# Start-up input loading: per-tile completion semaphores for x, the order of the first loads, and where the engines wait for the constants

A Trainium2 kernel in raw Bass, reviewed for correctness before it was run.

## The reference

~~~python
import jax, jax.numpy as jnp
from jax import lax
import numpy as np
D_MODEL = 1024
BATCH = 1
SEQ = 1024
DEPTH = 1
CHUNK = 64
HEAD_DIM = 64
ATT_HEADS = (D_MODEL // 2) // HEAD_DIM
ATT_KV_HEADS = ATT_HEADS // 4
ATT_GROUP = ATT_HEADS // ATT_KV_HEADS
WINDOW = 128
WINDOW_CHUNKS = WINDOW // CHUNK
RWKV_HEADS = (D_MODEL // 2) // HEAD_DIM
ATT_WIDTH = ATT_HEADS * HEAD_DIM
KV_WIDTH = ATT_KV_HEADS * HEAD_DIM
RWKV_WIDTH = RWKV_HEADS * HEAD_DIM
MIX_WIDTH = ATT_WIDTH + RWKV_WIDTH
DECAY_LORA = 64
AAA_LORA = 64
GATE_LORA = 128
ATT_PROJ = ATT_WIDTH + 2 * KV_WIDTH
RWKV_PROJ = 3 * RWKV_WIDTH + DECAY_LORA + AAA_LORA + GATE_LORA
IN_PROJ = ATT_PROJ + RWKV_PROJ
ATT_SPLITS = [ATT_WIDTH, ATT_WIDTH + KV_WIDTH]
RWKV_SPLITS = [RWKV_WIDTH, 2 * RWKV_WIDTH, 3 * RWKV_WIDTH,
               3 * RWKV_WIDTH + DECAY_LORA, 3 * RWKV_WIDTH + DECAY_LORA + AAA_LORA]
D_FF = 2816
CONV_WIDTH = 3
NORM_EPS = 1e-6
GN_EPS = HEAD_DIM * 1e-5
kernel_name = "hymba_swa_sink_rwkv7_convglu_sandwich"
def rms_norm(x, gain):
    xf = x.astype(jnp.float32)
    xf = xf * lax.rsqrt(jnp.mean(xf * xf, axis=-1, keepdims=True) + NORM_EPS)
    return (xf * gain.astype(jnp.float32)).astype(x.dtype)
def alibi_slopes(n):
    return jnp.exp2(-8.0 * jnp.arange(1, n + 1, dtype=jnp.float32) / n)
def sink_window_attention(q, k, v, sinks):
    b, s, _ = q.shape
    nc = s // CHUNK
    band = WINDOW_CHUNKS * CHUNK
    pad = (WINDOW_CHUNKS - 1) * CHUNK
    qb = q.reshape(b, nc, CHUNK, ATT_KV_HEADS, ATT_GROUP, HEAD_DIM)
    def band_of(t):
        tp = jnp.pad(t, ((0, 0), (pad, 0), (0, 0)))
        parts = [tp[:, w * CHUNK: w * CHUNK + s].reshape(b, nc, CHUNK, ATT_KV_HEADS, HEAD_DIM)
                 for w in range(WINDOW_CHUNKS)]
        return jnp.concatenate(parts, axis=2)
    kb, vb = band_of(k), band_of(v)
    scores = jnp.einsum('bcqkgd,bcskd->bckgqs', qb, kb).astype(jnp.float32) * (HEAD_DIM ** -0.5)
    qi = jnp.arange(CHUNK)[:, None]
    kj = jnp.arange(band)[None, :]
    dist = jnp.abs(qi + pad - kj).astype(jnp.float32)
    slopes = alibi_slopes(ATT_HEADS).reshape(ATT_KV_HEADS, ATT_GROUP)
    scores = scores - slopes[None, None, :, :, None, None] * dist
    key_chunk = jnp.arange(nc)[:, None] - (WINDOW_CHUNKS - 1) + jnp.arange(band)[None, :] // CHUNK
    valid = (key_chunk >= 0)[None, :, None, None, None, :]
    scores = jnp.where(valid, scores, -jnp.inf)
    sink = sinks.astype(jnp.float32).reshape(ATT_KV_HEADS, ATT_GROUP)[None, None, :, :, None, None]
    m = jnp.maximum(jnp.max(scores, axis=-1, keepdims=True), sink)
    e = jnp.exp(scores - m)
    probs = e / (jnp.sum(e, axis=-1, keepdims=True) + jnp.exp(sink - m))
    out = jnp.einsum('bckgqs,bcskd->bcqkgd', probs.astype(v.dtype), vb)
    return out.reshape(b, s, ATT_WIDTH)
def wkv7_scan(r, decay, k, v, kk, a):
    b, s, h, d = r.shape
    def step(state, inp):
        r_t, w_t, k_t, v_t, kk_t, a_t = inp
        sa = jnp.einsum('bhvk,bhk->bhv', state, -kk_t)
        state = (state * w_t[:, :, None, :]
                 + sa[..., None] * (kk_t * a_t)[:, :, None, :]
                 + v_t[..., None] * k_t[:, :, None, :])
        return state, jnp.einsum('bhvk,bhk->bhv', state, r_t)
    xs = tuple(jnp.moveaxis(t, 1, 0) for t in (r, decay, k, v, kk, a))
    s0 = jnp.zeros((b, h, d, d), jnp.float32)
    _, ys = lax.scan(step, s0, xs)
    return jnp.moveaxis(ys, 0, 1)
def rwkv7_time_mix(p, mu, w0, w_w2, a0, w_a2, w_g2, k_k, k_a, r_k, ln_w, ln_b):
    b, s, _ = p.shape
    f32 = jnp.float32
    prev = jnp.pad(p[:, :-1], ((0, 0), (1, 0), (0, 0)))
    p = p + (prev - p) * mu
    r, k, v, wd, ad, gd = jnp.split(p, RWKV_SPLITS, axis=-1)
    w = -jax.nn.softplus(-(w0 + jnp.tanh(wd) @ w_w2)) - 0.5
    a = jax.nn.sigmoid(a0 + ad @ w_a2)
    g = jax.nn.sigmoid(gd) @ w_g2
    heads = lambda t: t.astype(f32).reshape(b, s, RWKV_HEADS, HEAD_DIM)
    r, k, v, w, a = heads(r), heads(k), heads(v), heads(w), heads(a)
    kk = k * k_k.astype(f32).reshape(RWKV_HEADS, HEAD_DIM)
    kk = kk / jnp.maximum(jnp.sqrt(jnp.sum(kk * kk, axis=-1, keepdims=True)), 1e-12)
    k = k * (1.0 + (a - 1.0) * k_a.astype(f32).reshape(RWKV_HEADS, HEAD_DIM))
    decay = jnp.exp(-jnp.exp(w))
    y = wkv7_scan(r, decay, k, v, kk, a)
    mean = jnp.mean(y, axis=-1, keepdims=True)
    var = jnp.mean(jnp.square(y - mean), axis=-1, keepdims=True)
    yn = ((y - mean) * lax.rsqrt(var + GN_EPS)).reshape(b, s, RWKV_WIDTH)
    yn = yn * ln_w.astype(f32) + ln_b.astype(f32)
    bonus = jnp.sum(r * k * r_k.astype(f32), axis=-1, keepdims=True) * v
    out = (yn + bonus.reshape(b, s, RWKV_WIDTH)) * g.astype(f32)
    return out.astype(p.dtype)
def conv_glu_ffn(x, w_up, conv_w, conv_b, w_down):
    u = x @ w_up
    u = lax.conv_general_dilated(
        u, conv_w[:, None, :], window_strides=(1,), padding=[(CONV_WIDTH - 1, 0)],
        dimension_numbers=('NWC', 'WIO', 'NWC'), feature_group_count=u.shape[-1]) + conv_b
    gate, val = jnp.split(u, 2, axis=-1)
    return (jax.nn.gelu(gate, approximate=True) * val) @ w_down
def setup_inputs(seed: int = 0) -> dict:
    key = jax.random.key(seed)
    ks = jax.random.split(key, 24)
    L = DEPTH
    nrm = lambda k, shape, scale: jax.random.normal(k, shape, jnp.float32) * scale
    gain = lambda k, n: 1.0 + nrm(k, (L, n), 0.02)
    return {
        "x": nrm(ks[0], (BATCH, SEQ, D_MODEL), 1.0),
        "norm_mix_pre": gain(ks[1], D_MODEL),
        "w_in": nrm(ks[2], (L, D_MODEL, IN_PROJ), D_MODEL ** -0.5),
        "attn_sinks": nrm(ks[3], (L, ATT_HEADS), 0.5),
        "rwkv_mu": jax.random.uniform(ks[4], (L, RWKV_PROJ), jnp.float32, 0.0, 1.0),
        "rwkv_w0": jax.random.uniform(ks[5], (L, RWKV_WIDTH), jnp.float32, -5.0, 1.0),
        "rwkv_w_w2": nrm(ks[6], (L, DECAY_LORA, RWKV_WIDTH), DECAY_LORA ** -0.5),
        "rwkv_a0": nrm(ks[7], (L, RWKV_WIDTH), 0.1),
        "rwkv_w_a2": nrm(ks[8], (L, AAA_LORA, RWKV_WIDTH), AAA_LORA ** -0.5),
        "rwkv_w_g2": nrm(ks[9], (L, GATE_LORA, RWKV_WIDTH), GATE_LORA ** -0.5),
        "rwkv_k_k": 0.85 + nrm(ks[10], (L, RWKV_WIDTH), 0.05),
        "rwkv_k_a": 1.0 + nrm(ks[11], (L, RWKV_WIDTH), 0.05),
        "rwkv_r_k": nrm(ks[12], (L, RWKV_HEADS, HEAD_DIM), 0.1),
        "rwkv_ln_w": gain(ks[13], RWKV_WIDTH),
        "rwkv_ln_b": nrm(ks[14], (L, RWKV_WIDTH), 0.01),
        "w_out": nrm(ks[15], (L, MIX_WIDTH, D_MODEL), MIX_WIDTH ** -0.5),
        "norm_mix_post": gain(ks[16], D_MODEL),
        "norm_ffn_pre": gain(ks[17], D_MODEL),
        "ffn_w_up": nrm(ks[18], (L, D_MODEL, 2 * D_FF), D_MODEL ** -0.5),
        "ffn_conv_w": nrm(ks[19], (L, CONV_WIDTH, 2 * D_FF), CONV_WIDTH ** -0.5),
        "ffn_conv_b": nrm(ks[20], (L, 2 * D_FF), 0.01),
        "ffn_w_down": nrm(ks[21], (L, D_FF, D_MODEL), D_FF ** -0.5),
        "norm_ffn_post": gain(ks[22], D_MODEL),
    }
def reference(x, norm_mix_pre, w_in, attn_sinks, rwkv_mu, rwkv_w0, rwkv_w_w2, rwkv_a0,
              rwkv_w_a2, rwkv_w_g2, rwkv_k_k, rwkv_k_a, rwkv_r_k, rwkv_ln_w, rwkv_ln_b,
              w_out, norm_mix_post, norm_ffn_pre, ffn_w_up, ffn_conv_w, ffn_conv_b,
              ffn_w_down, norm_ffn_post):
    h = x
    for l in range(DEPTH):
        xn = rms_norm(h, norm_mix_pre[l])
        p = xn @ w_in[l]
        q, k, v = jnp.split(p[..., :ATT_PROJ], ATT_SPLITS, axis=-1)
        y_att = sink_window_attention(q, k, v, attn_sinks[l])
        y_rwkv = rwkv7_time_mix(p[..., ATT_PROJ:], rwkv_mu[l], rwkv_w0[l], rwkv_w_w2[l],
                                rwkv_a0[l], rwkv_w_a2[l], rwkv_w_g2[l], rwkv_k_k[l],
                                rwkv_k_a[l], rwkv_r_k[l], rwkv_ln_w[l], rwkv_ln_b[l])
        mix = jnp.concatenate([y_att, y_rwkv], axis=-1) @ w_out[l]
        h = h + rms_norm(mix, norm_mix_post[l])
        f = conv_glu_ffn(rms_norm(h, norm_ffn_pre[l]), ffn_w_up[l], ffn_conv_w[l],
                         ffn_conv_b[l], ffn_w_down[l])
        h = h + rms_norm(f, norm_ffn_post[l])
    return h
_drawn_inputs = setup_inputs
def setup_inputs(seed=0):
    import zlib
    import numpy as np
    out = dict(_drawn_inputs(seed))
    spreads = {}
    factors = {'attn_sinks': 3.284,
     'rwkv_ln_w': 3.805,
     'rwkv_ln_b': 7.996,
     'norm_mix_post': 3.477,
     'norm_ffn_pre': 3.439,
     'ffn_conv_b': 6.858,
     'norm_ffn_post': 4.904}
    for name, (base, spread) in spreads.items():
        noise = np.random.default_rng([zlib.crc32(name.encode()), seed]).standard_normal(out[name].shape)
        drawn = base * np.exp(spread * noise) if base else spread * noise
        out[name] = __import__('jax').numpy.asarray(drawn.astype(out[name].dtype))
    for name, factor in factors.items():
        out[name] = (out[name] * factor).astype(out[name].dtype)
    return out
~~~

## The kernel before

This version passed the check below.

Parts that the change does not touch are left out, as marked.

~~~python
from contextlib import ExitStack
import numpy as np
import concourse.bass as bass
from concourse import mybir
P = 128
D, SEQ, HALF, FF = 1024, 1024, 512, 2816
HALVES, NT = SEQ // HALF, HALF // P
KT = D // P
CH, HD, HEADS, NP = 64, 64, 8, 4
PJ = FF // P
WIN = 3 * CH
LEVELS = (1, 2, 4, 8, 16, 32)
RAWS, SPLITS = 4, 2
DECAY = float(np.exp(-0.5))
EPS, GN_EPS = 1e-6, HD * 1e-5
ATT = 768
HID = 1e30
F32, F32R = mybir.dt.float32, mybir.dt.float32r
ALU, ACT, AX = mybir.AluOpType, mybir.ActivationFunctionType, mybir.AxisListType.X
MU, W0, A0, KK_, KA, CW, CB, RK = 0, 14, 18, 22, 26, 30, 30 + 6 * PJ, 30 + 8 * PJ
NPAR = RK + 8
TURNS = [f"a{i}" for i in range(NT)] + [f"y{i}" for i in range(NT)]
class Steps:
    def __init__(self, sem, names, base, times):
        assert len(set(names)) == len(names)
        self.sem, self.names, self.base, self.times, self.at = sem, names, base, times, 0
    def after(self, name, it=0):
        return self.base + self.names.index(name) + 1 + it * len(self.names)
# ... lines 29 to 133 left out
def build(nc, a, out):
    with ExitStack() as ctx:
        def sem(name):
            return ctx.enter_context(nc.semaphore(name))
# ... lines 138 to 146 left out
        bank = [ctx.enter_context(nc.psum_tensor(f"bank{b}", [P, 512], F32)) for b in range(8)]
        par = sb("par", [P, NPAR])
        cst = sb("cst", [P, 128 * 10 + 32 + 8])
        ident, lower, upper, uppeq = (cst[:, 128 * n:128 * n + 128] for n in range(4))
        level = [cst[:, 512 + 128 * n:640 + 128 * n] for n in range(6)]
        ones8 = cst[:, 1280:1312].rearrange("p (a b) -> p a b", a=NP)
        sink = cst[:, 1312:1320]
        H = [sb(f"H{n}", [P, NP, HD]) for n in range(2)]
        HW = sb("HW", [P, NP, HD])
# ... lines 156 to 173 left out
        L = sb("L", [P, NT, 512])
# ... lines 175 to 204 left out
        G, MKA, MRB, MRK = (sb(n, [P, 2, NP, P]) for n in ("G", "MKA", "MRB", "MRK"))
# ... lines 206 to 209 left out
        X1, U, TAT = (sb(n, [P, 512]) for n in ("X1", "U", "TAT"))
        kw = sb("kw", [P, WIN])
        cursor[0] = max(cursor[0], endB)
        gyn, gsq, gb, lnw, lnb = (sb(n, [P, 512]) for n in ("gyn", "gsq", "gb", "lnw", "lnb"))
        gt = sb("gt", [P, P])
        E, Ei = (sb(n, [P, 512]) for n in ("E", "Ei"))
        endD = cursor[0]
        endD = cursor[0]
        cursor[0] = free
        ghi = sb("ghi", [P, PJ, HALF], F32R)
        glo = sb("glo", [P, PJ, HALF], F32R)
        hres = sb("hres", [P, NT, D])
        fo_at = cursor[0]
        cr = [[sb(f"cr{n}{m}", [P, 2 + HALF]) for m in range(2)] for n in range(2)]
        cc = [[sb(f"cc{n}{m}", [P, HALF]) for m in range(2)] for n in range(2)]
        gl = sb("gl", [P, HALF])
        endF = cursor[0]
        xt_at = free
        xn = nc.alloc_sbuf_tensor_at("s_xn", [P, NT, D], F32, offset=xt_at)
        jk = nc.alloc_sbuf_tensor_at("s_jk", [P, D], F32, offset=xhi_at + KT * HALF * 4)
        gain2 = nc.alloc_sbuf_tensor_at("s_gain2", [P, D], F32, offset=xt_at + 4096 * NT)
        pj = nc.alloc_sbuf_tensor_at("s_pj", [P, D], F32, offset=fo_at)
        fj = nc.alloc_sbuf_tensor_at("s_fj", [P, D], F32, offset=xt_at)
        xr, fo = (nc.alloc_sbuf_tensor_at(f"s_{n}", [P, NT, D], F32, offset=fo_at) for n in ("xr", "fo"))
        assert max(endB, endD, endF, cursor[0]) <= nc.sbuf_usable_end
        sems = {e: sem(f"{e}_steps") for e in ("pe", "act", "vec", "pool")}
        const_in, mix_in = sem("const_in"), sem("mix_in")
        w_in_ = [sem(f"w_raw{n}") for n in range(RAWS)]
        x_in, gain_in, h_in, y_out = sem("x_in"), sem("gain_in"), sem("h_in"), sem("y_out")
        halves, order = plan(sems)
        pe_steps, act_steps, vec_steps, pool_steps = (sems[n] for n in ("pe", "act", "vec", "pool"))
        def after(hf, phase, eng, name, it=0):
            return halves[hf][phase][eng].after(name, it)
        def tile_pass(ph, t):
            return t - 1 if ph == "mix" else 0
        def tile_counts(hf, ph, t):
            def done(eng, name):
                return after(hf, ph, eng, name, tile_pass(ph, t))
            def last(eng, name):
                if ph == "mix_first":
                    return halves[hf][ph][eng].base
                return after(hf, "mix", eng, name, tile_pass("mix", t - 1))
            return done, last
        class Pass:
            def __init__(self, hf, ph, it=0):
                self.steps, self.it = halves[hf][ph]["vec"], it
                self.step = self.steps.step
            def after(self, name):
                return self.steps.after(name, self.it)
        def begin(e, hf, phase, me):
            steps = halves[hf][phase]
            if hf or phase != "norm":
                e.wait_ge(pe_steps, steps["pe"].base)
                e.wait_ge(act_steps, steps["act"].base)
            e.wait_ge(vec_steps, steps["vec"].base)
            e.wait_ge(pool_steps, steps["pool"].base)
        w1 = a["w_in"].rearrange("(k p) n -> p k n", p=P)
# ... lines 267 to 269 left out
        UNITS = {"rkv": (4, 3), "lora": (4, 1), "q": (4, 1), "out": (8, 1), "up": (4, PJ // 2), "down0": (11, 1), "down1": (11, 1)}
# ... lines 271 to 292 left out
                return None
            stream = list(UNITS)
            before = stream[stream.index(ph) - 1]
            return hf - (ph == "rkv"), before, last_in(before, u, ring), UNITS[before][1] - 1
        def hi_done(hf, ph, u, it):
            if u >= SPLITS:
                return after(hf, ph, "act", f"s{u - SPLITS}", it)
            if not (isinstance(it, int) and it == 0):
                return after(hf, ph, "act", f"s{u + 2}", it - 1)
            where, name, last = {"rkv": ("norm", u, 0), "lora": ("rkv", u + 2, 2), "q": ("lora", u + 2, 0),
                                 "out": ("gate", u, 0), "up": ("out", u + 6, 0),
                                 "down0": ("up", u + 2, PJ // 2 - 1), "down1": ("down0", u + 9, 0)}[ph]
            if ph == "rkv" and hf:
                return after(hf - 1, "down1", "act", f"s{u + 9}")
            return after(hf, where, "act", f"s{name}", last)
        def split_hi(e, hf, ph, u, it, st, name):
            e.wait_ge(w_in_[u % RAWS], landed(hf, ph, u, it))
            used = slot_before(hf, ph, u, it, SPLITS)
            if used:
                e.wait_ge(pe_steps, after(used[0], used[1], "pe", f"u{used[2]}", used[3]))
            e.activation(whi[u % SPLITS][:], raw[u % RAWS][:], ACT.Copy).then_inc(act_steps, st.step(name))
        def split_lo(e, hf, ph, u, it):
            e.wait_ge(act_steps, hi_done(hf, ph, u, it))
            e.tensor_tensor(wlo[u % SPLITS][:], raw[u % RAWS][:], whi[u % SPLITS][:].bitcast(F32),
                            ALU.subtract).then_inc(pool_steps, halves[hf][ph]["pool"].step(f"u{u}"))
        block = ctx.enter_context(nc.Block())
        @block.sync
        def _(e):
            for dst, src in ((par, "par"), (cst, "cst")):
                e.dma_start(dst[:], a[src]).then_inc(const_in, 16)
            def load(hf, ph, u, it, src, dst=None):
                used = slot_before(hf, ph, u, it, RAWS)
                if used:
                    e.wait_ge(pool_steps, after(used[0], used[1], "pool", f"u{used[2]}", used[3]))
                slot = raw[u % RAWS][:] if dst is None else dst
                e.dma_start(slot, src).then_inc(w_in_[u % RAWS], 16)
            r3 = [raw[s][:].rearrange("p (k n) -> p k n", k=KT) for s in range(RAWS)]
            r2 = [raw[s][:].rearrange("p (k n) -> p k n", k=2) for s in range(RAWS)]
            xrow = a["x"].rearrange("(t p) d -> p t d", p=P)
            yrow = out.rearrange("(t p) d -> p t d", p=P)
            def x_tiles(hf):
                for i in range(NT):
                    e.dma_start(xr[:, i, :], xrow[:, hf * NT + i, :]).then_inc(x_in, 16)
                e.dma_start(gain[:], a["g_mix_pre"]).then_inc(gain_in, 16)
            def first_units(hf):
                for u in range(4):
                    load(hf, "rkv", u, 0, w1[:, :, ATT + P * u:ATT + P * u + P], r3[u])
            x_tiles(0)
            first_units(0)
            for hf in range(HALVES):
                for dst, src in ((spread, "spread"), (edge, "edge"), (table, "alibi" if hf else "first"),
                                 (chunks, "chunks"), (lora, "lora"), (wg2, "wg2")):
                    e.dma_start(dst[:], a[src]).then_inc(mix_in, 16)
                with e.Fori(1, 3) as g:
                    for u in range(4):
                        load(hf, "rkv", u, g, w1[:, :, bass.ds(g * 512 + (ATT + P * u), P)], r3[u])
                before = halves[hf - 1]["last"] if hf else halves[hf]["norm"]
                e.wait_ge(pe_steps, before["pe"].end())
                e.wait_ge(act_steps, before["act"].end())
                e.wait_ge(vec_steps, before["vec"].end())
                for dst, src in ((lnw, "ln_w"), (lnb, "ln_b")):
                    e.dma_start(dst[:], a[src]).then_inc(mix_in, 16)
                for u, c in enumerate((2304, 2432, 512, 640)):
                    load(hf, "lora", u, 0, w1[:, :, c:c + P], r3[u])
                for u in range(4):
                    load(hf, "q", u, 0, w1[:, :, HD * u:HD * u + HD], r3[u][:, :, 0:HD])
                    e.dma_start(r3[u][:, :, HD:P], w1[:, :, 256 + HD * u:320 + HD * u]).then_inc(w_in_[u], 16)
                e.wait_ge(act_steps, after(hf, "mix_end", "act", "Y"))
                e.wait_ge(vec_steps, after(hf, "mix_end", "vec", "Hb"))
                e.wait_ge(sems["pe"], halves[hf]["mix_end"]["pe"].end())
                e.dma_start(gain[:], a["g_mix_post"]).then_inc(gain_in, 16)
                for u in range(8):
                    if u == 6:
                        e.wait_ge(pe_steps, halves[hf]["gate"]["pe"].end())
                        e.wait_ge(act_steps, halves[hf]["gate"]["act"].end())
                        e.wait_ge(vec_steps, halves[hf]["gate"]["vec"].end())
                        e.wait_ge(pool_steps, halves[hf]["gate"]["pool"].end())
                        for i in range(NT):
                            e.dma_start(hres[:, i, :], xrow[:, hf * NT + i, :]).then_inc(h_in, 16)
                        e.dma_start(gain2[:], a["g_ffn_pre"]).then_inc(h_in, 16)
                    n, k = u // 4, 2 * (u % 4)
                    c = slice(512 * n, 512 * n + 512)
# ... lines 375 to 381 left out
                for n in range(2):
                    for u in range(11):
# ... lines 384 to 387 left out
                        if u == 5 and n == 1:
                            e.wait_ge(vec_steps, halves[hf]["down0"]["vec"].end())
                            e.dma_start(gain[:], a["g_ffn_post"]).then_inc(gain_in, 16)
                        load(hf, f"down{n}", u, 0, wd[:, 2 * u:2 * u + 2, 512 * n:512 * n + 512], r2[u % RAWS])
                if hf + 1 < HALVES:
                    first_units(hf + 1)
                    e.wait_ge(pe_steps, halves[hf]["down1"]["pe"].end())
                for i in range(NT):
                    e.wait_ge(vec_steps, after(hf, "last", "vec", f"y{i}"))
                    e.dma_start(yrow[:, hf * NT + i, :], hres[:, i, :]).then_inc(y_out, 16)
            e.wait_ge(y_out, 16 * NT * HALVES)
        @block.tensor
        def _(e):
            e.wait_ge(const_in, 32)
            def turn(hf, ph, name, dst, pieces):
                for n, src in enumerate(pieces):
                    m = e.transpose(dst[:, P * n:P * n + P], src, ident)
                m.then_inc(pe_steps, halves[hf][ph]["pe"].step(name))
            def norm_tile(hf, ph, i, src):
                e.wait_ge(vec_steps, after(hf, ph, "vec", f"xs{i}"))
                for b in range(2):
                    if i >= 2:
                        e.wait_ge(vec_steps, after(hf, ph, "vec", f"lo{i - 2}_{b}"))
                    turn(hf, ph, f"tr{i}_{b}", bank[2 * (i % 2) + b], [src[:, i, P * k:P * k + P] for k in range(4 * b, 4 * b + 4)])
            def columns(hf, ph, u, it, dst):
                e.wait_ge(pool_steps, after(hf, ph, "pool", f"u{u}", it))
# ... lines 414 to 455 left out
            def mix_tile(hf, ph, t):
# ... lines 457 to 590 left out
                for p in range(NP):
                    m = e.matmul(bank[7][:, 2 * p:2 * p + 2], RKp[:, P * p:P * p + P],
                                 par[:, RK + 2 * p:RK + 2 * p + 2], start=p == 0, stop=p == 3,
                                 skip_group_check=True)
                m.then_inc(pe_steps, st.step("bonus"))
# ... lines 596 to 640 left out
            for hf in range(HALVES):
                if hf == 0:
                    begin(e, hf, "norm", "pe")
                    for i in range(NT):
                        norm_tile(hf, "norm", i, xr)
                    e.wait_ge(vec_steps, after(hf, "norm", "vec", "lo3_1"))
                else:
# ... lines 648 to 672 left out
                        e.wait_ge(vec_steps, after(hf, "gate", "vec", f"lo_a{i}"))
                    if name == "y3":
                        e.wait_ge(pool_steps, after(hf, "gate", "pool", "gg"))
                    turn(hf, "gate", f"tr_{name}", bank[i], [(rows_y if n >= NT else rows_a)[:, i, P * k:P * k + P] for k in range(4)])
                begin(e, hf, "out", "pe")
                for u in range(8):
                    n = u // 4
                    rows(hf, "out", u, 0, xhi, xlo, 2 * (u % 4), bank[4 * n:4 * n + 4], 0, KT - 1)
                for i in range(NT):
                    norm_tile(hf, "post", i, xn)
                begin(e, hf, "up", "pe")
                with e.Fori(0, PJ // 2) as g:
                    for u in range(4):
                        e.wait_ge(act_steps, after(hf, "up", "act", f"e{'gv'[u % 2]}{u // 2}", g - 1))
                        columns(hf, "up", u, g, bank[u])
                e.wait_ge(vec_steps, after(hf, "up", "vec", "lo1", PJ // 2 - 2))
                for n in range(2):
                    if n:
                        e.wait_ge(act_steps, after(hf, "down0", "act", "f1"))
                        e.wait_ge(vec_steps, after(hf, "down0", "vec", "f3"))
                    for u in range(11):
                        if u == 10 and n == 0:
                            e.wait_ge(vec_steps, after(hf, "up", "vec", "lo1", PJ // 2 - 1))
                        if n == 0 and hf + 1 < HALVES and 5 <= u < 9:
                            norm_tile(hf, "down0", u - 5, xr)
                        rows(hf, f"down{n}", u, 0, ghi, glo, 2 * u, bank[4:8], 0, PJ - 1)
        @block.scalar
        def _(e):
            e.wait_ge(const_in, 32)
            def square(hf, ph, i, src, junk=jk):
                if i:
                    e.wait_ge(act_steps, after(hf, ph, "act", f"sq{i - 1}"))
                e.activation(junk[:], src[:, i, :], ACT.Square, accum_out=small[:, i:i + 1]).then_inc(act_steps, halves[hf][ph]["act"].step(f"sq{i}"))
            def root(hf, ph):
                e.wait_ge(vec_steps, after(hf, ph, "vec", "ms"))
                e.activation(small[:, 8:12], small[:, 4:8], ACT.Sqrt).then_inc(act_steps, halves[hf][ph]["act"].step("root"))
            def columns_hi(hf, ph, i):
                for b in range(2):
                    e.wait_ge(pe_steps, after(hf, ph, "pe", f"tr{i}_{b}"))
                    e.activation(xhi[:, 4 * b:4 * b + 4, P * i:P * i + P],
                                 bank[2 * (i % 2) + b][:].rearrange("p (k n) -> p k n", k=4), ACT.Copy).then_inc(act_steps, halves[hf][ph]["act"].step(f"hi{i}_{b}"))
            def ready(hf, ph, t, between=None):
                st = halves[hf][ph]["act"]
                before, shifted = (gyn, gsq) if ph == "prep" else (Lp, Ep)
                def tile(x):
                    return x[:, bass.ds(t, 1), :].rearrange("p a d -> p (a d)")
                it = tile_pass(ph, t - 1)
                if ph != "prep":
                    e.wait_ge(vec_steps, after(hf, ph, "vec", "wend", it))
                    e.wait_ge(pool_steps, tile_counts(hf, ph, t - 1)[1]("pool", "BP"))
                e.activation(E[:], tile(L), ACT.Exp, scale=-DECAY).then_inc(act_steps, st.step("E"))
                e.activation(Ei[:], tile(L), ACT.Exp, scale=DECAY).then_inc(act_steps, st.step("Ei"))
                e.wait_ge(vec_steps, after(hf, ph, "vec", "Lp", it))
                e.activation(shifted[:], before[:], ACT.Exp, scale=-DECAY).then_inc(act_steps, st.step("Ep"))
                if between:
                    between()
                    e.wait_ge(act_steps, after(hf, "prep", "act", "e3"))
                e.activation(qs[:], tile(qT).rearrange("p (j n) -> p j n", j=NP), ACT.Copy, scale=HD ** -0.5).then_inc(act_steps, st.step("qs"))
                e.activation(kw[:], kT[:, bass.ds(t * P + CH, WIN)], ACT.Copy).then_inc(act_steps, st.step("kw"))
            def mix_tile(hf, ph, t):
                st = halves[hf][ph]["act"]
                done, last = tile_counts(hf, ph, t)
                def act(name, dst, src, fn=ACT.Copy, **kw):
                    e.activation(dst, src, fn, **kw).then_inc(act_steps, st.step(name))
                def tile(x):
                    return x[:, bass.ds(t, 1), :].rearrange("p a d -> p (a d)")
# ... lines 739 to 772 left out
                for h in range(4, 8):
                    ex(h)
                e.wait_ge(vec_steps, done("vec", "sd"))
                act("esink", den8[:, 4, :], den8[:, 2, :], ACT.Exp)
                pt(0)
                T(4)
                if ph != "mix_first":
                    e.wait_ge(vec_steps, done("vec", "gvar"))
                    act("groot", den8[:, 7, :], den8[:, 6, :], ACT.Sqrt)
                pt(1)
                T(5)
                out_of("X1", X1[:], bank[1][:], "X1")
                pt(2)
                pt(3)
                out_of("TAT", TAT[:], bank[5][:], "TAT")
                for c in range(2):
                    cs, nm = slice(CH * c, CH * c + CH), "ab"[c]
                    for odd in range(2):
                        out_of(f"U{nm}{odd}", parity(U[cs, :], odd), parity_bank(ub[odd][cs, :]), "UA" + nm)
                    if c == 0 and ph != "mix_end":
                        ready(hf, ph, t + 1)
                e.wait_ge(pe_steps, done("pe", "YU"))
                for odd, nm in enumerate(("Y0", "Y")):
                    act(nm, parity(tile(rows_y), odd), parity_bank(yb[odd]))
            for hf in range(HALVES):
                if hf == 0:
                    begin(e, hf, "norm", "act")
                    for i in range(NT):
                        e.wait_ge(x_in, 16 * NT)
                        square(hf, "norm", i, xr)
                    root(hf, "norm")
                    for i in range(NT):
                        columns_hi(hf, "norm", i)
                    for u in range(2):
                        split_hi(e, hf, "rkv", u, 0, halves[hf]["norm"]["act"], f"s{u}")
                st = halves[hf]["rkv"]["act"]
                def project(g, last):
                    for n in range(4):
                        if n < 2:
                            split_hi(e, hf, "rkv", n + 2, g, st, f"s{n}")
                        elif last:
                            split_hi(e, hf, "lora", n - 2, 0, st, f"s{n}")
                        else:
                            split_hi(e, hf, "rkv", n - 2, g + 1, st, f"s{n}")
                        e.wait_ge(y_out, 16 * NT * hf) if hf and n == 0 else None
                        e.wait_ge(pe_steps, after(hf, "rkv", "pe", f"u{n}", g))
                        e.wait_ge(vec_steps, after(hf, "rkv", "vec", f"c{n - 2}" if n >= 2 else f"c{n + 2}", g if n >= 2 else g - 1))
                        e.activation(shr[n % 2][:, 1:1 + HALF], bank[n][:], ACT.Copy).then_inc(act_steps, st.step(f"e{n}"))
                with e.Fori(0, 2) as g:
                    project(g, False)
                project(2, True)
                st = halves[hf]["lora"]["act"]
                dst = [shr[0][:, 1:1 + HALF], shr[1][:, 1:1 + HALF], kT[:, P:P + HALF], vT[:]]
                def squares(p):
                    k_p = rkv[:, 1, :, P * p:P * p + P]
                    e.activation(sq[p][:].rearrange("p (t n) -> p t n", t=NT), k_p, ACT.Square,
                                 scale=par[:, KK_ + p:KK_ + p + 1]).then_inc(act_steps, st.step(f"sq{p}"))
                for n in range(4):
                    if n < 2:
                        split_hi(e, hf, "lora", n + 2, 0, st, f"s{n}")
                        e.wait_ge(vec_steps, after(hf, "rkv", "vec", f"c{n + 2}", 2))
                    else:
                        split_hi(e, hf, "q", n - 2, 0, st, f"s{n}")
                    if n == 3:
# ... lines 837 to 849 left out
                for p in range(NP):
                    for nm, dst_, off, b in (("w", sig, W0, 4), ("a", av, A0, 5)):
                        e.wait_ge(pe_steps, after(hf, "q", "pe", f"{nm}{p}"))
                        e.activation(dst_[:, :, P * p:P * p + P],
                                     bank[b][:].rearrange("p (t n) -> p t n", t=NT), ACT.Sigmoid,
                                     bias=par[:, off + p:off + p + 1]).then_inc(act_steps, st.step(f"{nm}_{p}"))
                    if p == 0:
                        e.wait_ge(pe_steps, after(hf, "q", "pe", "vt"))
# ... lines 858 to 932 left out
                        if u < 2:
                            split_hi(e, hf, "up", u + 2, g, st, f"s{u}")
                        elif last:
                            split_hi(e, hf, "down0", u - 2, 0, st, f"s{u}")
                        else:
                            split_hi(e, hf, "up", u - 2, g + 1, st, f"s{u}")
                        e.wait_ge(pe_steps, after(hf, "up", "pe", f"u{u}", g))
                        e.wait_ge(vec_steps, after(hf, "up", "vec", f"k{k}{n}", g - 1))
                        e.activation(cr[n][m][:, 2:2 + HALF], bank[u][:], ACT.Copy).then_inc(act_steps, st.step(f"e{k}{n}"))
                        if m:
                            e.wait_ge(vec_steps, after(hf, "up", "vec", f"0g{n}", g))
                            e.wait_ge(vec_steps, after(hf, "up", "vec", f"m{1 - n}", g if n else g - 1))
                            e.activation(gl[:], cc[n][0][:], ACT.Gelu_apprx_tanh).then_inc(act_steps, st.step(f"ge{n}"))
                with e.Fori(0, PJ // 2 - 1) as g:
                    hidden(g, False)
                hidden(PJ // 2 - 1, True)
                for n in range(2):
                    ph = f"down{n}"
                    st = halves[hf][ph]["act"]
                    for u in range(11):
                        if u < 9:
                            split_hi(e, hf, ph, u + 2, 0, st, f"s{u}")
                        elif n == 0:
                            split_hi(e, hf, "down1", u - 9, 0, st, f"s{u}")
                        elif hf + 1 < HALVES:
                            split_hi(e, hf + 1, "rkv", u - 9, 0, st, f"s{u}")
                        if n == 0 and hf + 1 < HALVES:
                            if u in (2, 3):
                                e.wait_ge(x_in, 16 * NT * (hf + 2))
                                e.wait_ge(pe_steps, halves[hf]["up"]["pe"].end())
                                square(hf, ph, 2 * u - 4, xr)
                                square(hf, ph, 2 * u - 3, xr)
                            elif u == NT:
                                root(hf, ph)
                            elif 0 <= u - NT - 1 < NT:
                                columns_hi(hf, ph, u - NT - 1)
                    e.wait_ge(pe_steps, after(hf, ph, "pe", "u10"))
                    for i in range(2):
                        e.activation(fo[:, i, 512 * n:512 * n + 512], bank[4 + i][:], ACT.Copy).then_inc(act_steps, st.step(f"f{i}"))
                begin(e, hf, "last", "act")
                for i in range(NT):
                    square(hf, "last", i, fo, fj)
                root(hf, "last")
        @block.vector
        def _(e):
            for n, cell in enumerate((shcar[:], cvcar[:], vA[:, 0, :], H[0][:])):
                e.memset(cell, 0.0).then_inc(sems["vec"], 1)
            e.wait_ge(const_in, 32)
            def rstd(v, hf, ph):
                e.wait_ge(act_steps, after(hf, ph, "act", "sq3"))
                e.tensor_scalar(small[:, 4:8], small[:, 0:4], 1.0 / D, EPS, ALU.mult, ALU.add).then_inc(vec_steps, v.step("ms"))
                e.wait_ge(act_steps, after(hf, ph, "act", "root"))
                e.reciprocal(small[:, 12:16], small[:, 8:12]).then_inc(vec_steps, v.step("rstd"))
                e.wait_ge(vec_steps, v.after("rstd"))
            def columns_lo(v, hf, ph, i):
                for b in range(2):
                    e.wait_ge(act_steps, after(hf, ph, "act", f"hi{i}_{b}"))
                    cols = (slice(None), slice(4 * b, 4 * b + 4), slice(P * i, P * i + P))
                    e.tensor_tensor(xlo[cols], bank[2 * (i % 2) + b][:].rearrange("p (k n) -> p k n", k=4), xhi[cols].bitcast(F32), ALU.subtract).then_inc(vec_steps, v.step(f"lo{i}_{b}"))
            def norm(v, hf, ph, src, dst, gains):
                rstd(v, hf, ph)
                e.wait_ge(gain_in, 16 * gains)
                def scaled(i):
                    e.scalar_tensor_tensor(dst[:, i, :], src[:, i, :], small[:, 12 + i:13 + i], gain[:], ALU.mult, ALU.mult).then_inc(vec_steps, v.step(f"xs{i}"))
                scaled(0)
                for i in range(NT):
                    if i + 1 < NT:
                        scaled(i + 1)
                    columns_lo(v, hf, ph, i)
            def shift_tile(v, n, copied, mu, car, dst, four=True):
                s = shr[n % 2]
                e.tensor_copy(s[:, 0:1], car).then_inc(vec_steps, v.step(f"b{n}"))
                e.wait_ge(act_steps, copied)
                e.wait_ge(vec_steps, v.after(f"b{n}"))
                e.tensor_tensor(shd[:], s[:, 0:HALF], s[:, 1:1 + HALF], ALU.subtract).then_inc(vec_steps, v.step(f"d{n}"))
                e.wait_ge(vec_steps, v.after(f"d{n}"))
# ... lines 1009 to 1045 left out
            def mix_tile(hf, ph, t):
# ... lines 1047 to 1052 left out
                def over(x):
                    return x.unsqueeze(1).to_broadcast([P, NP, P])
                def masked(name, dst, odd, b, mask, src=None):
                    e.wait_ge(pe_steps, done("pe", name))
                    e.tensor_tensor(dst[:, odd], four(b[:]), over(mask), ALU.mult).then_inc(vec_steps, v.step(name))
# ... lines 1058 to 1118 left out
                e.wait_ge(act_steps, done("act", "esink"))
                e.tensor_tensor(den8[:, 4, :], den8[:, 3, :], den8[:, 4, :], ALU.add).then_inc(vec_steps, v.step("den"))
                e.wait_ge(vec_steps, v.after("den"))
                e.reciprocal(den8[:, 0, :], den8[:, 4, :]).then_inc(vec_steps, v.step("rden"))
                Y(6)
                TT(6)
                if ph != "mix_end":
                    ready(hf, ph, t + 1, 0)
                e.wait_ge(pe_steps, done("pe", "bonus"))
                e.tensor_copy(small[:, 32:40], bank[7][:, 0:8]).then_inc(vec_steps, v.step("bon"))
                for c in range(2):
                    nm = "ab"[c]
                    e.wait_ge(pe_steps, done("pe", "HB" + nm))
                    e.wait_ge(pool_steps, done("pool", "W" + nm))
                    b = bank[5] if c == 0 else bank[2]
                    e.tensor_tensor(H[1 - c][:], HW[:], b[:, 0:NP * HD].rearrange("p (a n) -> p a n", a=NP), ALU.add).then_inc(vec_steps, v.step("H" + nm))
                    if c == 0:
                        e.wait_ge(pe_steps, done("pe", "PV"))
                        e.wait_ge(vec_steps, v.after("rden"))
                        e.tensor_tensor(rows_a[:, bass.ds(t, 1), :].rearrange("p a (h n) -> p (a h) n", h=HEADS), bank[6][:].rearrange("p (h n) -> p h n", h=HEADS),
                                        den8[:, 0, :].unsqueeze(2).to_broadcast([P, HEADS, CH]), ALU.mult).then_inc(vec_steps, v.step("PV"))
                    if c == 0 and ph != "mix_end":
                        e.wait_ge(pool_steps, last("pool", "BP"))
                        ready(hf, ph, t + 1, 1)
            for hf in range(HALVES):
                if hf == 0:
                    begin(e, hf, "norm", "vec")
                    norm(Pass(hf, "norm"), hf, "norm", xr, xr, 1)
                begin(e, hf, "rkv", "vec")
                if hf:
                    e.wait_ge(y_out, 16 * NT * hf)
                with e.Fori(0, 3) as g:
                    v = Pass(hf, "rkv", g)
                    for n in range(4):
                        shift_tile(v, n, after(hf, "rkv", "act", f"e{n}", g),
                                   par[:, bass.ds(g * 4 + n, 1)], shcar[:, bass.ds(g * 4 + n, 1)],
                                   rkv[:, bass.ds(g, 1), :, P * n:P * n + P].rearrange("p a t n -> p (a t) n"))
                v = Pass(hf, "lora")
                e.wait_ge(mix_in, 128 * (hf + 1))
                for n, dst in enumerate((wa, gd)):
                    shift_tile(v, n, after(hf, "lora", "act", f"e{n}"), par[:, 12 + n:13 + n],
                               shcar[:, 12 + n:13 + n], dst[:], four=False)
                for p in range(NP):
                    e.tensor_scalar(kk[:, :, P * p:P * p + P], rkv[:, 1, :, P * p:P * p + P], par[:, KK_ + p:KK_ + p + 1], None, ALU.mult).then_inc(vec_steps, v.step(f"kr{p}"))
                v = Pass(hf, "q")
                e.wait_ge(act_steps, after(hf, "q", "act", "root"))
                e.tensor_scalar(rn[:, 1, :], rn[:, 0, :], 1e-12, None, ALU.max).then_inc(vec_steps, v.step("nmax"))
                e.wait_ge(vec_steps, v.after("nmax"))
                e.reciprocal(rn[:, 2, :], rn[:, 1, :]).then_inc(vec_steps, v.step("rn"))
                for p in range(NP):
                    part = (slice(None), slice(None), slice(P * p, P * p + P))
                    k_p = rkv[:, 1, :, P * p:P * p + P]
                    tmp = shd[:].rearrange("p (t n) -> p t n", t=NT)
                    if p:
                        e.wait_ge(vec_steps, v.after(f"k{p - 1}"))
                    e.wait_ge(act_steps, after(hf, "q", "act", f"a_{p}"))
                    e.tensor_scalar(tmp, av[part], 1.0, par[:, KA + p:KA + p + 1], ALU.subtract, ALU.mult).then_inc(vec_steps, v.step(f"t{p}"))
                    e.wait_ge(vec_steps, v.after(f"t{p}"))
                    e.scalar_tensor_tensor(k_p, tmp, 1.0, k_p, ALU.add, ALU.mult).then_inc(vec_steps, v.step(f"k{p}"))
# ... lines 1178 to 1221 left out
                e.wait_ge(vec_steps, v.after("prstd"))
                e.wait_ge(gain_in, 16 * (3 * hf + 2))
                e.wait_ge(h_in, 16 * (NT + 1) * (hf + 1))
                def mixture(i):
                    e.scalar_tensor_tensor(xn[:, i, 0:512], bank[i][:], small[:, 40 + i:41 + i], gain[:, 0:512], ALU.mult, ALU.mult).then_inc(vec_steps, v.step(f"ma{i}"))
# ... lines 1227 to 1253 left out
                with e.Fori(0, PJ // 2) as g:
                    v = Pass(hf, "up", g)
                    for n in range(2):
                        def col(first, m):
                            return par[:, bass.ds(g * 2 + (first + PJ * m + n), 1)]
                        gv = list(enumerate("gv"))
                        for m, k in gv:
# ... lines 1261 to 1276 left out
                for n in range(2):
                    ph = f"down{n}"
                    v = Pass(hf, ph)
                    if n == 0 and hf + 1 < HALVES:
                        norm(v, hf, ph, xr, xr, 3)
                    e.wait_ge(pe_steps, after(hf, ph, "pe", "u10"))
                    for i in (2, 3):
# ... lines 1284 to 1286 left out
                rstd(v, hf, "last")
                e.wait_ge(gain_in, 16 * (4 + 2 * hf))
                for i in range(NT):
                    e.scalar_tensor_tensor(fo[:, i, :], fo[:, i, :], small[:, 12 + i:13 + i], gain[:], ALU.mult, ALU.mult).then_inc(vec_steps, v.step(f"m{i}"))
# ... lines 1291 to 1293 left out
        def _(e):
            for cell in (kT[:, 0:P], HW[:], rn[:, 0, :]):
                e.memset(cell, 0.0).then_inc(sems["pool"], 1)
            e.wait_ge(const_in, 32)
            def tt(hf, ph, name, dst, x, y, op):
                e.tensor_tensor(dst, x, y, op).then_inc(pool_steps, halves[hf][ph]["pool"].step(name))
# ... lines 1300 to 1405 left out
def kernel(**inputs):
# ... lines 1407 to 1417 left out
    for h in range(HEADS):
        bonus[HD * (h % 2):HD * (h % 2) + HD, h] = rk[h]
    par = np.concatenate([tall(x["rwkv_mu"][0]), tall(x["rwkv_w0"][0]), tall(x["rwkv_a0"][0]), tall(x["rwkv_k_k"][0]),
                          tall(x["rwkv_k_a"][0])] + [tall(x["ffn_conv_w"][0, n]) for n in range(3)]
                         + [tall(x["ffn_conv_b"][0]), bonus], 1)
    cst = np.concatenate([eye, lower, upper, uppeq, *levels, ones8.reshape(P, -1),
                          wide(x["attn_sinks"])], 1)
    feed = {
        "x": x["x"][0], "w_in": x["w_in"][0], "w_out": x["w_out"][0], "ffn_w_up": x["ffn_w_up"][0],
        "ffn_w_down": x["ffn_w_down"][0], "par": par, "cst": cst, "spread": spread, "alibi": alibi, "first": first,
        "edge": np.ascontiguousarray(alibi[:, :, 0:CH]),
        "chunks": chunks, "lora": np.concatenate([x["rwkv_w_w2"][0], x["rwkv_w_a2"][0]], 0),
# ... lines 1430 to 1435 left out
    for name, v in feed.items():
        v = np.ascontiguousarray(v)
        arrays[f"in_{name}"] = v
        aps[name] = nc.dram_tensor(f"in_{name}", v.shape, mybir.dt.from_np(v.dtype), kind="ExternalInput").ap()
    out = nc.dram_tensor("out", (SEQ, D), F32, kind="ExternalOutput").ap()
# ... lines 1441 to 1444 left out
~~~

## The change

The first normalisation should start as soon as the first tile of x has landed, not after all four tiles and the two constant tables. The loads of x and the gain therefore go out before `par` and `cst`, and each tile of x gets its own semaphore so that its square waits for that tile alone. ScalarE and VectorE wait for the constants only after their part of the first norm phase, which does not use them. The second half's prefetch of x waits on the same four semaphores at their next value.

~~~diff
--- before.py
+++ after.py
@@ -234,9 +234,10 @@
         assert max(endB, endD, endF, cursor[0]) <= nc.sbuf_usable_end
         sems = {e: sem(f"{e}_steps") for e in ("pe", "act", "vec", "pool")}
         const_in, mix_in = sem("const_in"), sem("mix_in")
         w_in_ = [sem(f"w_raw{n}") for n in range(RAWS)]
-        x_in, gain_in, h_in, y_out = sem("x_in"), sem("gain_in"), sem("h_in"), sem("y_out")
+        x_in = [sem(f"x_in{i}") for i in range(NT)]
+        gain_in, h_in, y_out = sem("gain_in"), sem("h_in"), sem("y_out")
         halves, order = plan(sems)
         pe_steps, act_steps, vec_steps, pool_steps = (sems[n] for n in ("pe", "act", "vec", "pool"))
         def after(hf, phase, eng, name, it=0):
             return halves[hf][phase][eng].after(name, it)
@@ -317,10 +318,8 @@
                             ALU.subtract).then_inc(pool_steps, halves[hf][ph]["pool"].step(f"u{u}"))
         block = ctx.enter_context(nc.Block())
         @block.sync
         def _(e):
-            for dst, src in ((par, "par"), (cst, "cst")):
-                e.dma_start(dst[:], a[src]).then_inc(const_in, 16)
             def load(hf, ph, u, it, src, dst=None):
                 used = slot_before(hf, ph, u, it, RAWS)
                 if used:
                     e.wait_ge(pool_steps, after(used[0], used[1], "pool", f"u{used[2]}", used[3]))
@@ -331,14 +330,16 @@
             xrow = a["x"].rearrange("(t p) d -> p t d", p=P)
             yrow = out.rearrange("(t p) d -> p t d", p=P)
             def x_tiles(hf):
                 for i in range(NT):
-                    e.dma_start(xr[:, i, :], xrow[:, hf * NT + i, :]).then_inc(x_in, 16)
+                    e.dma_start(xr[:, i, :], xrow[:, hf * NT + i, :]).then_inc(x_in[i], 16)
                 e.dma_start(gain[:], a["g_mix_pre"]).then_inc(gain_in, 16)
             def first_units(hf):
                 for u in range(4):
                     load(hf, "rkv", u, 0, w1[:, :, ATT + P * u:ATT + P * u + P], r3[u])
             x_tiles(0)
+            for dst, src in ((par, "par"), (cst, "cst")):
+                e.dma_start(dst[:], a[src]).then_inc(const_in, 16)
             first_units(0)
             for hf in range(HALVES):
                 for dst, src in ((spread, "spread"), (edge, "edge"), (table, "alibi" if hf else "first"),
                                  (chunks, "chunks"), (lora, "lora"), (wg2, "wg2")):
@@ -697,9 +698,8 @@
                             norm_tile(hf, "down0", u - 5, xr)
                         rows(hf, f"down{n}", u, 0, ghi, glo, 2 * u, bank[4:8], 0, PJ - 1)
         @block.scalar
         def _(e):
-            e.wait_ge(const_in, 32)
             def square(hf, ph, i, src, junk=jk):
                 if i:
                     e.wait_ge(act_steps, after(hf, ph, "act", f"sq{i - 1}"))
                 e.activation(junk[:], src[:, i, :], ACT.Square, accum_out=small[:, i:i + 1]).then_inc(act_steps, halves[hf][ph]["act"].step(f"sq{i}"))
@@ -797,15 +797,16 @@
             for hf in range(HALVES):
                 if hf == 0:
                     begin(e, hf, "norm", "act")
                     for i in range(NT):
-                        e.wait_ge(x_in, 16 * NT)
+                        e.wait_ge(x_in[i], 16)
                         square(hf, "norm", i, xr)
                     root(hf, "norm")
                     for i in range(NT):
                         columns_hi(hf, "norm", i)
                     for u in range(2):
                         split_hi(e, hf, "rkv", u, 0, halves[hf]["norm"]["act"], f"s{u}")
+                    e.wait_ge(const_in, 32)
                 st = halves[hf]["rkv"]["act"]
                 def project(g, last):
                     for n in range(4):
                         if n < 2:
@@ -957,9 +958,10 @@
                         elif hf + 1 < HALVES:
                             split_hi(e, hf + 1, "rkv", u - 9, 0, st, f"s{u}")
                         if n == 0 and hf + 1 < HALVES:
                             if u in (2, 3):
-                                e.wait_ge(x_in, 16 * NT * (hf + 2))
+                                for i in range(NT):
+                                    e.wait_ge(x_in[i], 16 * (hf + 2))
                                 e.wait_ge(pe_steps, halves[hf]["up"]["pe"].end())
                                 square(hf, ph, 2 * u - 4, xr)
                                 square(hf, ph, 2 * u - 3, xr)
                             elif u == NT:
@@ -976,9 +978,8 @@
         @block.vector
         def _(e):
             for n, cell in enumerate((shcar[:], cvcar[:], vA[:, 0, :], H[0][:])):
                 e.memset(cell, 0.0).then_inc(sems["vec"], 1)
-            e.wait_ge(const_in, 32)
             def rstd(v, hf, ph):
                 e.wait_ge(act_steps, after(hf, ph, "act", "sq3"))
                 e.tensor_scalar(small[:, 4:8], small[:, 0:4], 1.0 / D, EPS, ALU.mult, ALU.add).then_inc(vec_steps, v.step("ms"))
                 e.wait_ge(act_steps, after(hf, ph, "act", "root"))
@@ -1143,8 +1144,9 @@
             for hf in range(HALVES):
                 if hf == 0:
                     begin(e, hf, "norm", "vec")
                     norm(Pass(hf, "norm"), hf, "norm", xr, xr, 1)
+                    e.wait_ge(const_in, 32)
                 begin(e, hf, "rkv", "vec")
                 if hf:
                     e.wait_ge(y_out, 16 * NT * hf)
                 with e.Fori(0, 3) as g:
~~~

## The check

The check is the build for the chip, then a run in the instruction-level simulator with its race detector on. The run must end, and the outputs must be finite and agree with the reference within bounds. The ways it can end:

A. it passes
B. a data race: two accesses to the same memory (SBUF, PSUM or DRAM) that nothing orders, a PSUM bank conflict among them
C. a semaphore race: a wait that different increments can meet, or an increment or clear that is not ordered with a wait and can change what the wait sees
D. deadlock or hang: instructions wait on each other for ever, whether the build finds the cycle, the simulator stops, or the run times out
E. NaN or inf turns up in an output or on the way
F. wrong values: finite, but they differ from the reference by more than the check allows
G. a read of memory that was never written or still holds another tile's data, or an access out of bounds
H. the build refuses the kernel: no space, an operand or instruction that the hardware rules do not allow, or a check of the builder such as low-precision accumulation
I. the chip stops the program with an error

## The review, before the run

**Constants (`par`, `cst`), the riskiest part.** The sync engine writes them; TensorE, ScalarE and VectorE read them. Reordering the DMAs proves nothing about completion: the Trainium skill's page "DMA: Bandwidth & Descriptors" says completion is not FIFO per issuing engine. Each reader therefore needs `const_in >= 32` before its first use.
- TensorE and Pool keep the wait at the top of their blocks, so `ident` in `norm_tile` is covered.
- ScalarE before its moved wait runs four things. `square` touches `xr`, `jk` and `small`; `root` touches `small`. `columns_hi` copies banks to `xhi`; `split_hi` copies `raw` to `whi`. None takes a `par` or `cst` operand. Its first visible `par` use is `scale=par[:, KK_ + p:...]` in `lora`, after the wait.
- VectorE before its moved wait runs `rstd`, `scaled` and `columns_lo`, on `small`, `xr`, `gain`, banks, `xhi` and `xlo`. Its first `par` use is the `mu` argument of `shift_tile` in `rkv`, after the wait.
- Both moved waits sit under `if hf == 0`. Half 1 follows in the same engine's program order, so once is enough. `const_in` reaches 32 and never changes again.

**What the early wait ordered besides.** Nothing precedes the two constant DMAs on sync in the old version, so `const_in` ordered only their writes. The memsets are still ordered for norm by `begin`, which waits `vec_steps` and `pool_steps` at their bases (4 and 3 increments). The x DMAs were never ordered against those memsets, before or after, and the earlier version passed.

**`x_in[i]`, counts.** `x_tiles(0)` adds 16 to each of the four, and ScalarE waits `x_in[i] >= 16` before `sq{i}`. The prefetch call is not shown, but the wait it serves is. For `hf = 0`, `16 * (hf + 2)` is 32, the sum of two loads. With `HALVES = 2` that branch runs only for `hf = 0`, so 48 is never asked for. The old totals were 64 and 128 on one semaphore, the same loads.

Not if a semaphore's second 16 comes after its first wait. Sync waits `before["act"].end()` of norm in half 0 before the lora loads, so `sq0` to `sq3` are done long before `down0`. The split also matches the same DMA page's advice of one semaphore per in-flight slot. A single counter at 16, 32, 48 would have been unsafe for per-tile waits; four counters are not.

**`xr` readers beyond ScalarE.** VectorE reads and overwrites `xr` in `scaled(i)` after `rstd` waits `sq3`. ScalarE has by then passed all four `x_in[i]` waits in order, so every tile is visible. TensorE follows `xs{i}`. A square on tile i while tile i+1 is landing touches disjoint columns.

**`down0` prefetch.** The new loop waits all four semaphores at both u = 2 and u = 3, before any square. Its `i` shadows nothing used later; `square` takes its index as an argument, and the next loop rebinds `i`.

**Other buffers.** `jk` writes are chained by the `sq{i-1}` wait. `xlo`, which appears to share those bytes, is written only after `sq3`. `gain_in` increments and waits are unchanged (16, 32, 48, 64, 80, 96).

**Deadlock.** Sync issues x, gain, constants and the four first units with no wait between them, since no ring slot has been used yet. ScalarE needs VectorE's `ms` and TensorE's `tr`; TensorE needs `const_in`, which depends on no engine. No cycle appears.

**Build and numerics.** The visible code holds 14 semaphores before and 17 after, of the 256 on the core, of which some are reserved. Waits are not counted by `Steps`, so planned values do not move. No arithmetic changes.

**Least trusted place.** The omitted lines: a leftover scalar use of `x_in` there would fail at build. Every shown reader of raw x goes through the ScalarE squares, so no other wait is needed, and the second call goes through the edited `x_tiles`.

Chances: A 0.94, B 0.02, C 0.01, D 0.01, E 0.002, F 0.005, G 0.005, H 0.007, I 0.001.

Forecast: A.

## The result

The version passed the check.

## Which parts matter

Each of these was run through the same check:

- the change without its part at lines 341 to 701 (from `first_units(0)`) of the kernel before: deadlocked ("DeadlockException: Deadlock detected! / simulate(): machine quiescent with 7 timeline(s) still parked — deadlock: /   core 0 I-10187: parked on SemWait { wait: SyncWait { sync_type: semaphore, id: 104, ant_name: Some("const_in"), wait_mode: sem_ge_imm, wait_value: Some(32), wait_reg: None }, receive_overhead_ns: 8 }")

## Why

**The constants.** In the version after the change, sync issues `x_tiles(0)`, then the two loads ending in `.then_inc(const_in, 16)`, then `first_units(0)`. These two loads are the only visible source of `const_in`, and 2 × 16 = 32 is what every reader waits for. TensorE stops at `e.wait_ge(const_in, 32)` at the top of its block, and so does Pool after its three memsets. On sync the loads stand before the `Fori(1, 3)` loads, whose reuse of a `raw` slot waits on `pool_steps`. So no engine that waits for the constants holds up their issue.

**The run with a part left out.** That part covers two places: the insertion of the two loads before `first_units(0)`, and the removal of ScalarE's wait at the top of its block. Without it the loads are still deleted from the top of the sync block and are issued nowhere. TensorE, Pool (after its three memsets) and ScalarE then open with a wait for 32, and no increment to meet it is left in the visible code. The tool names exactly this: `const_in`, `wait_value: Some(32)`. It is a missing signal, not a cycle. The message prints one parked instruction of 7 timelines and does not say which engine it belongs to. The run shows that the re-issued loads are necessary; it does not test how far down they could move.

**The later waits.** ScalarE now waits after the half-0 norm phase. Before that it runs `square`, `root`, `columns_hi` and `split_hi`, none of which names `par` or `cst`. Its first visible use is `scale=par[:, KK_ + p:KK_ + p + 1]` in `lora`. VectorE waits just before `begin(e, hf, "rkv", "vec")`, and its first visible use is the `mu` operand of `shift_tile` after that. `const_in` never changes after 32, so one wait per engine, under `if hf == 0`, serves both halves.

**The four x semaphores.** Each gets 16 per half. ScalarE waits `x_in[i]` at 16 before the square of tile i. It waits for 32 in `down0` of half 0, from `16 * (hf + 2)`. That branch needs `hf + 1 < HALVES`, so 48 is never asked for. VectorE overwrites `xr` only after `sq3`, and ScalarE has passed all four waits by then.

**Small slips that would break it (all not run).**
- One shared `x_in` with waits at 16, 32, 48 and 64: the Trainium skill's page "DMA: Bandwidth & Descriptors" says a later transfer's engine completions can fill the count early, so a square could read a tile that has not landed.
- Keeping `16 * NT * (hf + 2)`, which is 128, on a semaphore that only reaches 32: ScalarE would wait for ever.
- Moving the constant loads below the `Fori(1, 3)` loads: sync would wait for Pool there, and Pool would wait for `const_in` at its top.

**What is not settled.** VectorE's moved wait and the split of `x_in` were not left out in any run shown. In the visible code the moved waits of ScalarE and VectorE also stand behind TensorE's: `columns_lo` waits for `hi{i}_{b}`, `columns_hi` for `tr{i}_{b}`, and TensorE issues that transpose after its own wait for `const_in`. So a later place for VectorE's wait, such as below the `rkv` loop, need not break the order on `par`. Nothing shows whether start-up became faster. The lines left out are covered only by the pass of the whole version.

## On a chip

The pass leaves real DMA timing open, and with it whether the first square starts any earlier; nothing shown measures that. For correctness, the visible waits on `x_in` and `const_in` ask for the full count of all loads issued so far on the semaphore, which the skill's DMA page gives as the only value that means all data has landed; no chip run is shown.

## The review in hindsight

The forecast of A was right. The deciding step was to list what ScalarE and VectorE execute between the old and the new place of `e.wait_ge(const_in, 32)`, and to find no `par` or `cst` operand there. The second was the count of 16 and 32 on each `x_in[i]`, with 48 excluded by `hf + 1 < HALVES`.

The deadlock paragraph says that "TensorE needs `const_in`, which depends on no engine". The run with a part left out bears on this line: once the two loads are gone, the wait for `const_in` is what remains parked. The review also asked what else the early wait had ordered and answered it from the old issue order and the waits in `begin`, which covers another way such a move can go wrong.

No real flaw appears in the steps that can be checked.

## What to carry to other kernels

When a wait is moved later, list every instruction the engine now runs before it and check its operands against what the wait protected; then check what else that wait happened to order.
When a load is moved, check that its increments are still issued, and issued before any wait on the same queue that depends on an engine waiting for that load. A load dropped in the move leaves its waiters parked for ever, as the run here shows.
When one DMA semaphore is split into several, recompute every wait value for the new count per semaphore, and where transfers in flight together are waited for separately, give each its own semaphore.
